# Start-up normalisation, square scratch, gain application and early split of one weight slot in a hand-synchronised two-layer kernel

A Trainium2 kernel in raw Bass, reviewed for correctness before it was run.

## The reference

~~~python
import jax, jax.numpy as jnp
from jax import lax
import numpy as np
D_MODEL = 1024
BATCH = 1
SEQ = 256
DEPTH = 2
N_A_LAYERS = DEPTH // 2
N_B_LAYERS = DEPTH - N_A_LAYERS
CONV_WIDTH = 3
D_FF = ((8 * D_MODEL // 3 + 127) // 128) * 128
HEAD_DIM = 128
N_HEADS = D_MODEL // HEAD_DIM
BLOCK_SIZE = 256
TOP_K_BLOCKS = 3
Q_CHUNK = 128
EPS = 1e-6
kernel_name = "yoco_shortconv_moba_convffn"
def rmsnorm(x, g):
    xf = x.astype(jnp.float32)
    y = xf * lax.rsqrt(jnp.mean(xf * xf, axis=-1, keepdims=True) + EPS)
    return (y * g.astype(jnp.float32)).astype(x.dtype)
def causal_dwconv(x, w):
    c = x.shape[-1]
    return lax.conv_general_dilated(
        x, w[:, None, :].astype(x.dtype), window_strides=(1,),
        padding=[(CONV_WIDTH - 1, 0)], dimension_numbers=("NWC", "WIO", "NWC"),
        feature_group_count=c)
def short_conv_mixer(h, w_in, w_conv, w_out):
    bg, cg, xv = jnp.split(h @ w_in, 3, axis=-1)
    return (bg * causal_dwconv(cg * xv, w_conv)) @ w_out
def conv_ffn(h, w_up, w_conv, b_conv, w_down):
    g, u = jnp.split(h @ w_up, 2, axis=-1)
    g = causal_dwconv(g, w_conv) + b_conv.astype(h.dtype)
    return (jax.nn.silu(g) * u) @ w_down
def alibi_slopes(n_heads):
    return jnp.asarray([2.0 ** (-8.0 * (i + 1) / n_heads) for i in range(n_heads)], dtype=jnp.float32)
def shared_kv(x, kv_norm, w_kv):
    b, s, _ = x.shape
    h = rmsnorm(x, kv_norm)
    k, v = jnp.split(h @ w_kv, 2, axis=-1)
    n_blocks = -(-s // BLOCK_SIZE)
    pad = n_blocks * BLOCK_SIZE - s
    def to_blocks(t):
        t = t.reshape(b, s, N_HEADS, HEAD_DIM).transpose(0, 2, 1, 3)
        t = jnp.pad(t, ((0, 0), (0, 0), (0, pad), (0, 0)))
        return t.reshape(b, N_HEADS, n_blocks, BLOCK_SIZE, HEAD_DIM)
    k_blocks, v_blocks = to_blocks(k), to_blocks(v)
    k_mean = jnp.mean(k_blocks.astype(jnp.float32), axis=3)
    return k_blocks, v_blocks, k_mean
def moba_attention(q, k_blocks, v_blocks, k_mean):
    b, h, s, dh = q.shape
    n_blocks = k_blocks.shape[2]
    n_chunks = s // Q_CHUNK
    k_eff = min(TOP_K_BLOCKS, n_blocks)
    scale = dh ** -0.5
    slopes = alibi_slopes(h)[None, :, None, None]
    bi = jnp.arange(b)[:, None, None, None]
    hi = jnp.arange(h)[None, :, None, None]
    offs = jnp.arange(BLOCK_SIZE, dtype=jnp.int32)
    kbs = k_eff * BLOCK_SIZE
    def chunk(c):
        start = c * Q_CHUNK
        q_c = lax.dynamic_slice_in_dim(q, start, Q_CHUNK, axis=2)
        pos_q = start + jnp.arange(Q_CHUNK, dtype=jnp.int32)
        own = start // BLOCK_SIZE
        gate = jnp.einsum("bhqd,bhnd->bhqn", q_c.astype(jnp.float32), k_mean)
        gate = jnp.where(jnp.arange(n_blocks) < own, gate, -jnp.inf)
        _, idx = lax.top_k(gate, k_eff)
        sel_valid = idx < own
        k_sel = k_blocks[bi, hi, idx]
        v_sel = v_blocks[bi, hi, idx]
        s_sel = jnp.einsum("bhqd,bhqjsd->bhqjs", q_c, k_sel).astype(jnp.float32) * scale
        dist_sel = (pos_q[None, None, :, None, None] - (idx[..., None] * BLOCK_SIZE + offs)).astype(jnp.float32)
        s_sel = jnp.where(sel_valid[..., None], s_sel - slopes[..., None] * dist_sel, -jnp.inf)
        k_own = lax.dynamic_index_in_dim(k_blocks, own, axis=2, keepdims=False)
        v_own = lax.dynamic_index_in_dim(v_blocks, own, axis=2, keepdims=False)
        s_own = jnp.einsum("bhqd,bhsd->bhqs", q_c, k_own).astype(jnp.float32) * scale
        dist_own = pos_q[:, None] - (own * BLOCK_SIZE + offs)[None, :]
        s_own = jnp.where(dist_own >= 0, s_own - slopes * dist_own.astype(jnp.float32), -jnp.inf)
        logits = jnp.concatenate([s_sel.reshape(b, h, Q_CHUNK, kbs), s_own], axis=-1)
        p = jax.nn.softmax(logits, axis=-1)
        p_sel = p[..., :kbs].reshape(b, h, Q_CHUNK, k_eff, BLOCK_SIZE).astype(q.dtype)
        p_own = p[..., kbs:].astype(q.dtype)
        return (jnp.einsum("bhqjs,bhqjsd->bhqd", p_sel, v_sel)
                + jnp.einsum("bhqs,bhsd->bhqd", p_own, v_own))
    outs = lax.map(chunk, jnp.arange(n_chunks, dtype=jnp.int32))
    return outs.transpose(1, 2, 0, 3, 4).reshape(b, h, s, dh)
def setup_inputs(seed: int = 0) -> dict:
    key = jax.random.key(seed)
    ks = jax.random.split(key, 16)
    D, F = D_MODEL, D_FF
    def nrm(k, shape, fan_in):
        return jax.random.normal(k, shape, jnp.float32) * (fan_in ** -0.5)
    def gain(k, shape):
        return 1.0 + 0.05 * jax.random.normal(k, shape, jnp.float32)
    return {
        "x": jax.random.normal(ks[0], (BATCH, SEQ, D), jnp.float32),
        "norm_mix": gain(ks[1], (DEPTH, D)),
        "norm_ffn": gain(ks[2], (DEPTH, D)),
        "ffn_w_up": nrm(ks[3], (DEPTH, D, 2 * F), D),
        "ffn_conv": nrm(ks[4], (DEPTH, CONV_WIDTH, F), CONV_WIDTH),
        "ffn_conv_b": 0.01 * jax.random.normal(ks[5], (DEPTH, F), jnp.float32),
        "ffn_w_down": nrm(ks[6], (DEPTH, F, D), F),
        "a_w_in": nrm(ks[7], (N_A_LAYERS, D, 3 * D), D),
        "a_conv": nrm(ks[8], (N_A_LAYERS, CONV_WIDTH, D), CONV_WIDTH),
        "a_w_out": nrm(ks[9], (N_A_LAYERS, D, D), D),
        "kv_norm": gain(ks[10], (D,)),
        "w_kv": nrm(ks[11], (D, 2 * D), D),
        "b_w_q": nrm(ks[12], (N_B_LAYERS, D, D), D),
        "b_w_o": nrm(ks[13], (N_B_LAYERS, D, D), D),
        "final_norm": gain(ks[14], (D,)),
    }
def reference(x, norm_mix, norm_ffn, ffn_w_up, ffn_conv, ffn_conv_b, ffn_w_down,
              a_w_in, a_conv, a_w_out, kv_norm, w_kv, b_w_q, b_w_o, final_norm):
    b, s, d = x.shape
    k_blocks = v_blocks = k_mean = None
    for i in range(DEPTH):
        h = rmsnorm(x, norm_mix[i])
        if i < N_A_LAYERS:
            x = x + short_conv_mixer(h, a_w_in[i], a_conv[i], a_w_out[i])
        else:
            j = i - N_A_LAYERS
            q = (h @ b_w_q[j]).reshape(b, s, N_HEADS, HEAD_DIM).transpose(0, 2, 1, 3)
            o = moba_attention(q, k_blocks, v_blocks, k_mean)
            x = x + o.transpose(0, 2, 1, 3).reshape(b, s, d) @ b_w_o[j]
        x = x + conv_ffn(rmsnorm(x, norm_ffn[i]), ffn_w_up[i], ffn_conv[i], ffn_conv_b[i], ffn_w_down[i])
        if i == N_A_LAYERS - 1:
            k_blocks, v_blocks, k_mean = shared_kv(x, kv_norm, w_kv)
    return rmsnorm(x, final_norm)
_drawn_inputs = setup_inputs
def setup_inputs(seed=0):
    import zlib
    import numpy as np
    out = dict(_drawn_inputs(seed))
    spreads = {}
    factors = {'ffn_conv_b': 8.0, 'kv_norm': 3.929}
    for name, (base, spread) in spreads.items():
        noise = np.random.default_rng([zlib.crc32(name.encode()), seed]).standard_normal(out[name].shape)
        drawn = base * np.exp(spread * noise) if base else spread * noise
        out[name] = __import__('jax').numpy.asarray(drawn.astype(out[name].dtype))
    for name, factor in factors.items():
        out[name] = (out[name] * factor).astype(out[name].dtype)
    return out
~~~

## The kernel before

This version passed the check below.

Parts that the change does not touch are left out, as marked.

~~~python
from contextlib import ExitStack
import concourse.bass as bass
from concourse import mybir
F32 = mybir.dt.float32
F32R = mybir.dt.float32r
ALU = mybir.AluOpType
ACT = mybir.ActivationFunctionType
AX_X = mybir.AxisListType.X
P = 128
EPS = 1e-6
RAW = 6
SPLIT = 3
MASKED = -1e30
WARM = 20
def build(nc, x, norm_mix, norm_ffn, ffn_w_up, ffn_conv, ffn_conv_b, ffn_w_down,
          a_w_in, a_conv, a_w_out, kv_norm, w_kv, b_w_q, b_w_o, final_norm, out):
    _, S, D = x.shape
    F = ffn_conv.shape[2]
    KD = D // P
    NH = D // P
    TAPS = ffn_conv.shape[1]
    UNITS = F // (2 * P)
    FT = F // P
    COLS = KD * 256
    SCALE = float(P) ** -0.5
    SLOPE = [2.0 ** (-8.0 * (h + 1) / NH) for h in range(NH)]
    assert S == 2 * P and D == 1024 and UNITS * 2 * P == F and COLS == 2 * D and UNITS % 2 == 1
    A_IN, A_B, A_OUT = 0, KD, KD + KD // 2
    FFN = [A_OUT + KD // 2, 0]
# ... lines 30 to 33 left out
    SLOTS = FFN[1] + 3 * UNITS
    TURN = 2 * 3
    assert TURN % RAW == 0 and TURN % SPLIT == 0
    TURNS = (UNITS - 3) // 2
# ... lines 38 to 49 left out
    with ExitStack() as ctx:
        def sb(name, shape, dt=F32):
            return ctx.enter_context(nc.sbuf_tensor(name, shape, dt))
        def sem(name):
            return ctx.enter_context(nc.semaphore(name))
        raw = sb("raw", [P, RAW, COLS])
        w_hi = sb("w_hi", [P, SPLIT, COLS], F32R)
        w_lo = sb("w_lo", [P, SPLIT, COLS], F32R)
        xs = sb("xs", [P, 2, D])
        hA_hi = sb("hA_hi", [P, KD, S], F32R)
        hA_lo = sb("hA_lo", [P, KD, S], F32R)
# ... lines 61 to 65 left out
        v_lo = sb("v_lo", [P, 2, D], F32R)
        kq_hi = sb("kq_hi", [P, 2, 2, 512], F32R)
        kq_lo = sb("kq_lo", [P, 2, 2, 512], F32R)
        pt_hi = sb("pt_hi", [P, 2, 384], F32R)
        pt_lo = sb("pt_lo", [P, 2, 384], F32R)
        scratch = sb("scratch", [P, 2 * D])
        gain = sb("gain", [P, D])
        dist = sb("dist", [P, 384])
        ident = sb("ident", [P, P])
        par_rows = sb("par_rows", [P, 3, P])
        a_par = sb("a_par", [P, TAPS * KD])
        f_par = sb("f_par", [P, 2, (TAPS + 1) * FT])
        sumsq = sb("sumsq", [P, 2, 2])
        msq = sb("msq", [P, 2, 2])
        rstd = sb("rstd", [P, 2])
        minus_half = sb("minus_half", [P, 1])
        mx = sb("mx", [P, 2, 2])
        nbias = sb("nbias", [P, 2, 2])
        psums = sb("psums", [P, 2, 2])
        rinv = sb("rinv", [P, 2, 2])
        normed = scratch[:].rearrange("p (t n) -> p t n", t=2)
        conv_out = scratch[:].rearrange("p (f n) -> p f n", f=KD)
        glu = scratch[:, 0:1024].rearrange("p (b e n) -> p b e n", b=2, e=2)
        logits = scratch[:, 0:768].rearrange("p (e n) -> p e n", e=2)
        opening = scratch[:, 1024:2048].rearrange("p (b n) -> p b n", b=2)
        c_sb = gain[:, 0:512]
        cx = gain[:, 512:1024].rearrange("p (e n) -> p e n", e=2)
        act_hi = kq_hi[:].rearrange("p a b n -> p (a b n)")[:, 0:1024].rearrange("p (b e n) -> p b e n", b=2, e=2)
        act_lo = kq_lo[:].rearrange("p a b n -> p (a b n)")[:, 0:1024].rearrange("p (b e n) -> p b e n", b=2, e=2)
        bank = [ctx.enter_context(nc.psum_tensor(f"proj{i}", [P, 512], F32)) for i in range(2)]
        acc = [[ctx.enter_context(nc.psum_tensor(f"acc{t}{h}", [P, 512], F32)) for h in range(2)] for t in range(2)]
        tr = [ctx.enter_context(nc.psum_tensor(f"tr{i}", [P, 512], F32)) for i in range(2)]
        landed = [sem(f"landed{r}") for r in range(RAW)]
        x_in = [sem("x_in0"), sem("x_in1")]
        gain0_in = sem("gain0_in")
        gain_in = sem("gain_in")
        par_in = sem("par_in")
        consts = sem("consts")
        zeroed = sem("zeroed")
        w_hi_ready = sem("w_hi_ready")
        w_lo_ready = sem("w_lo_ready")
        ahead_hi = sem("ahead_hi")
        ahead_lo = sem("ahead_lo")
        slot_done = sem("slot_done")
        acc_done = sem("acc_done")
        par_T = sem("par_T")
        par_ready = sem("par_ready")
        x_new = sem("x_new")
        squared = sem("squared")
        ms_part = sem("ms_part")
        ms_full = sem("ms_full")
        rstd_ready = sem("rstd_ready")
        normed_ready = sem("normed_ready")
        x_T = sem("x_T")
        opening_copied = sem("opening_copied")
# ... lines 121 to 155 left out
        AHEAD = [FFN[0] + 1, V0 + 1, FFN[1] + 1]
# ... lines 157 to 160 left out
        STAT = [0, 1, 2, 2, 3, 4]
        GAIN = [norm_mix[0], norm_ffn[0], kv_norm, norm_mix[1], norm_ffn[1], final_norm]
        HID = [(hA_hi, hA_lo), (hA_hi, hA_lo), (hA_hi, hA_lo), (hB_hi, hB_lo), (hA_hi, hA_lo)]
        LAST = [A_OUT + KD // 2 - 1, FFN[0] + 3 * UNITS - 1, O0 + KD // 2 - 1, FFN[1] + 3 * UNITS - 1]
        def step4(n, t, h):
            return 4 * n + 2 * t + h + 1
        block = ctx.enter_context(nc.Block())
        @block.sync
        def _(sp):
            def load(s, src, turn=None):
                if s >= RAW:
                    sp.wait_ge(w_lo_ready, after(s - RAW + 1, turn, TURN))
                sp.dma_start(raw[:, s % RAW, :].rearrange("p (k n) -> p k n", k=src.shape[1]), src).then_inc(landed[s % RAW], 16)
            def wide(w, c0):
                return w[:, :, bass.ds(c0, 256)]
            def ffn_loads(l, j, turn=None):
                s, at = gate_slot(l, j), after(j, turn, 2)
                load(s, wide(up_rows[l], at * 256), turn)
                load(s + 1, wide(up_rows[l], at * 256 + F), turn)
                if j:
                    load(s + 2, down_rows[l][:, bass.ds(at * 2 - 2, 2), :], turn)
            def ffn_stream(l):
                ffn_loads(l, 0)
                with sp.Fori(0, TURNS) as turn:
                    ffn_loads(l, 1, turn)
                    ffn_loads(l, 2, turn)
                for j in (UNITS - 2, UNITS - 1):
                    ffn_loads(l, j)
                load(FFN[l] + 3 * UNITS - 1, down_rows[l][:, 2 * UNITS - 2:2 * UNITS, :])
            sp.dma_start(xs[:, 0, :], x_rows[:, 0, :]).then_inc(x_in[0], 16)
            sp.dma_start(gain[:], GAIN[0].rearrange("(a n) -> a n", a=1).to_broadcast([P, D])).then_inc(gain0_in, 16)
            halves = raw[:, 0, :].rearrange("p (g k n) -> p g k n", g=2, n=256)
            for g, landing in enumerate((first_landed, landed[0])):
                sp.dma_start(halves[:, g], in_rows[:, 4 * g:4 * g + 4, D:D + 256]).then_inc(landing, 16)
                if g == 0:
                    sp.dma_start(xs[:, 1, :], x_rows[:, 1, :]).then_inc(x_in[1], 16)
            load(1, wide(in_rows, 2 * D))
            load(2, wide(in_rows, D + 256))
            sp.dma_start(par_rows[0:TAPS * KD, 0, :], a_conv[0].rearrange("t (k n) -> (t k) n", n=P)).then_inc(par_in, 16)
            for l in range(2):
                sp.dma_start(par_rows[0:TAPS * FT, 1 + l, :],
                             ffn_conv[l].rearrange("t (k n) -> (t k) n", n=P)).then_inc(par_in, 16)
                sp.dma_start(par_rows[TAPS * FT:(TAPS + 1) * FT, 1 + l, :],
                             ffn_conv_b[l].rearrange("(k n) -> k n", n=P)).then_inc(par_in, 16)
            load(3, wide(in_rows, 2 * D + 256))
# ... lines 206 to 221 left out
            for t in range(2):
                for h in range(2):
                    sp.wait_ge(normed_ready, step4(5, t, h))
                    sp.dma_start(out_rows[:, t, 512 * h:512 * h + 512],
                                 normed[:, t, 512 * h:512 * h + 512]).then_inc(stored, 16)
            sp.wait_ge(stored, 64)
        @block.gpsimd
        def _(pool):
            def root(z, t):
                pool.wait_ge(ms_full, 2 * z + t + 1)
                pool.tensor_tensor(rstd[:, t:t + 1], msq[:, t, 1:2], minus_half[:], ALU.pow).then_inc(rstd_ready, 1)
            pool.memset(ident[:], 0.0).then_inc(zeroed, 1)
            pool.memset(minus_half[:], -0.5).then_inc(zeroed, 1)
            pool.wait_ge(zeroed, 2)
            pool.affine_select(out=ident[:], in_=ident[:], compare_op=ALU.not_equal, fill=1.0, base=0,
                               pattern=[[-1, P]], channel_multiplier=1).then_inc(consts, 1)
            pool.iota(dist[:, 0:128], pattern=[[1, 128]], base=0, channel_multiplier=-1,
                      allow_small_or_imprecise_dtypes=True).then_inc(zeroed, 1)
            pool.iota(dist[:, 128:384], pattern=[[1, 256]], base=-P, channel_multiplier=-1,
                      allow_small_or_imprecise_dtypes=True).then_inc(zeroed, 1)
            pool.wait_ge(zeroed, 4)
            pool.affine_select(out=dist[:, 0:128], in_=dist[:, 0:128], compare_op=ALU.is_ge, fill=MASKED, base=0,
                               pattern=[[-1, 128]], channel_multiplier=1).then_inc(consts, 1)
            pool.affine_select(out=dist[:, 128:384], in_=dist[:, 128:384], compare_op=ALU.is_ge, fill=MASKED, base=P,
                               pattern=[[-1, 256]], channel_multiplier=1).then_inc(consts, 1)
            root(0, 0)
            root(0, 1)
            for z in range(1, 5):
                root(z, 0)
                root(z, 1)
        @block.scalar
        def _(act):
            def hi(s, turn=None):
                if s >= SLOTS or s in AHEAD:
                    return
                act.wait_ge(landed[s % RAW], after(16 * (s // RAW + 1), turn, 16))
                if s >= SPLIT:
                    act.wait_ge(slot_done, after(s - SPLIT + 1, turn, TURN))
                act.activation(split_slot(s)[0], raw[:, s % RAW, :], ACT.Copy).then_inc(w_hi_ready, 2 if s + 1 in AHEAD else 1)
            def hi_ahead(o):
                s = AHEAD[o]
                act.wait_ge(landed[s % RAW], 16 * (s // RAW + 1))
                if o == 2:
                    act.wait_ge(slot_done, O0)
                act.activation(split_slot(s)[0], raw[:, s % RAW, :], ACT.Copy).then_inc(ahead_hi, 1)
            def square(z, t, h):
                part = xs[:, t, 512 * h:512 * h + 512]
                if z == 0:
                    act.wait_ge(x_in[t], 16)
                else:
                    act.wait_ge(x_new, step4(z - 1, t, h))
                act.activation(normed[:, t, 512 * h:512 * h + 512], part, ACT.Square,
                               accum_out=sumsq[:, t, h:h + 1]).then_inc(squared, 1)
            def h_hi(n, t, h):
                act.wait_ge(x_T, step4(n, t, h))
                act.activation(HID[n][0][:, 4 * h:4 * h + 4, P * t:P * t + P],
                               tr[h][:].rearrange("p (k n) -> p k n", k=4), ACT.Copy).then_inc(h_hi_ready, 1)
            def load_gain(n):
                if n > 1:
                    act.wait_ge(normed_ready, step4(n - 1, 1, 1))
                else:
                    act.wait_ge(a_conv_done, KD)
                act.dma_start(gain[:], GAIN[n].rearrange("(a n) -> a n", a=1).to_broadcast([P, D])).then_inc(gain_in, 16)
            def boundary(r, n):
                for h in range(2):
                    square(r + 1, 0, h)
                if n < 5:
                    for h in range(2):
                        h_hi(n, 0, h)
                for h in range(2):
                    square(r + 1, 1, h)
# ... lines 293 to 296 left out
            def copy_opening(s, b, o):
                act.wait_ge(slot_done, s + b + 1)
                act.activation(opening[:, b, :], bank[b][:], ACT.Copy).then_inc(opening_copied, 1)
            def unit(l, j, turn=None):
                s, U = gate_slot(l, j), l * UNITS + j
                g = glu[:, U % 2]
# ... lines 303 to 335 left out
            def exp(h):
                e = h % 2
                act.wait_ge(nbias_ready, h + 1)
                for t, cols in ((0, slice(0, 128)), (1, slice(128, 384))):
                    act.activation(logits[:, e, cols], logits[:, e, cols], ACT.Exp, bias=nbias[:, e, t:t + 1],
                                   scale=SCALE, accum_out=psums[:, e, t:t + 1]).then_inc(exp_ready, 1)
            def kq(i):
                act.wait_ge(slot_done, KQ0 + i + 1)
                act.activation(kq_hi[:, i // 2 % 2, i % 2, :], bank[i % 2][:], ACT.Copy).then_inc(kq_hi_ready, 1)
            def v(i):
                act.wait_ge(slot_done, V0 + i + 1)
                act.activation(v_hi[:, :, 256 * i:256 * i + 256],
                               bank[i % 2][:].rearrange("p (t n) -> p t n", t=2), ACT.Copy).then_inc(v_hi_ready, 1)
            def first_half_hi():
                act.wait_ge(first_landed, 16)
                act.activation(w_hi[:, 0, 0:COLS // 2], raw[:, 0, 0:COLS // 2], ACT.Copy).then_inc(first_hi, 1)
            for h in range(2):
                square(0, 0, h)
            first_half_hi()
            for h in range(2):
                h_hi(0, 0, h)
            for h in range(2):
                square(0, 1, h)
            act.wait_ge(landed[0], 16)
            act.activation(w_hi[:, 0, COLS // 2:], raw[:, 0, COLS // 2:], ACT.Copy).then_inc(w_hi_ready, 1)
            for h in range(2):
                h_hi(0, 1, h)
            hi(1)
            hi(2)
            for i in range(KD // 2):
                if i == 0:
                    for b in range(2):
                        copy_opening(A_IN, b, 0)
                        hi(3 + b)
                    act.wait_ge(opening_T, 1)
                else:
                    act.wait_ge(slot_done, A_IN + 2 * i + 1)
                    act.wait_ge(cx_ready, i)
                act.activation(c_sb, (bank[0] if i else tr[0])[:], ACT.Copy).then_inc(c_copied, 1)
                if i:
                    hi(2 * i + 3)
# ... lines 377 to 394 left out
            for i in range(KD // 2):
                v(i)
                if i >= 2:
                    for h in range(2):
                        h_hi(3, i - 2, h)
                if i == 2:
                    load_gain(4)
                hi(V0 + i + 3)
            kq(0)
            hi(KQ0 + 3)
            for p in range(NH // 2):
                kq(2 * p + 1)
                hi(KQ0 + 2 * p + 4)
                exp(2 * p)
                exp(2 * p + 1)
                if p < NH // 2 - 1:
                    kq(2 * p + 2)
                for e in range(2):
                    act.wait_ge(probs_T, 2 * p + e + 1)
                    act.activation(pt_hi[:, e, :], tr[e][:, 0:384], ACT.Copy).then_inc(pt_hi_ready, 1)
                hi(KQ0 + 2 * p + 5)
                for e in range(2):
                    act.wait_ge(heads_out, 2 * p + e + 1)
                    act.activation(mix_hi[:, 2 * p + e, :], tr[e][:, 0:256], ACT.Copy).then_inc(mix_hi_ready, 1)
            hi_ahead(2)
            hi(O0 + 4)
            boundary(2, 4)
            ffn(1)
            boundary(3, 5)
        @block.vector
        def _(dve):
            def lo(s, turn=None):
                if s >= SLOTS or s in AHEAD:
                    return
                dve.wait_ge(w_hi_ready, after(s + 1, turn, TURN))
                whi, wlo = split_slot(s)
                dve.tensor_tensor(wlo, raw[:, s % RAW, :], whi.bitcast(F32),
                                  ALU.subtract).then_inc(w_lo_ready, 2 if s + 1 in AHEAD else 1)
            def lo_ahead(o):
                dve.wait_ge(ahead_hi, o + 1)
                whi, wlo = split_slot(AHEAD[o])
                dve.tensor_tensor(wlo, raw[:, AHEAD[o] % RAW, :], whi.bitcast(F32), ALU.subtract).then_inc(ahead_lo, 1)
            def residual(r, t, h):
                dve.wait_ge(*((slot_done, LAST[r] + 1) if t and h else (acc_done, 3 * r + 2 * t + h + 1)))
                part = xs[:, t, 512 * h:512 * h + 512]
                dve.tensor_tensor(part, part, acc[t][h][:], ALU.add).then_inc(x_new, 1)
            def mean_square(z, t):
                dve.wait_ge(squared, step4(z, t, 0))
                dve.tensor_scalar(msq[:, t, 0:1], sumsq[:, t, 0:1], 1.0 / D, EPS, ALU.mult, ALU.add).then_inc(ms_part, 1)
                dve.wait_ge(squared, step4(z, t, 1))
                dve.wait_ge(ms_part, 2 * z + t + 1)
                dve.tensor_scalar(msq[:, t, 1:2], sumsq[:, t, 1:2], 1.0 / D, msq[:, t, 0:1],
                                  ALU.mult, ALU.add).then_inc(ms_full, 1)
            def normalise(n, t):
                dve.wait_ge(*((gain_in, 16 * n) if n else (gain0_in, 16)))
                dve.wait_ge(rstd_ready, 2 * STAT[n] + t + 1)
                for h in range(2):
                    cols = slice(512 * h, 512 * h + 512)
                    dve.scalar_tensor_tensor(out=normed[:, t, cols], in0=xs[:, t, cols], scalar=rstd[:, t:t + 1],
                                             in1=gain[:, cols], op0=ALU.mult, op1=ALU.mult).then_inc(normed_ready, 1)
            def h_lo(n, t):
                for h in range(2):
                    dve.wait_ge(h_hi_ready, step4(n, t, h))
                    dve.tensor_tensor(HID[n][1][:, 4 * h:4 * h + 4, P * t:P * t + P],
                                      tr[h][:].rearrange("p (k n) -> p k n", k=4),
                                      HID[n][0][:, 4 * h:4 * h + 4, P * t:P * t + P].bitcast(F32),
                                      ALU.subtract).then_inc(h_lo_ready, 1)
            def boundary(r, n):
                residual(r, 0, 0)
                residual(r, 0, 1)
                mean_square(r + 1, 0)
                normalise(n, 0)
                residual(r, 1, 0)
                if n < 5:
                    h_lo(n, 0)
                residual(r, 1, 1)
                mean_square(r + 1, 1)
                normalise(n, 1)
                if n < 5:
                    h_lo(n, 1)
            def unit(l, j, turn=None):
                s, U = gate_slot(l, j), l * UNITS + j
                g = glu[:, U % 2]
                gate, up = bank if j else tr
                if j == 0:
                    lo(s + 2)
                    lo(s + 3)
                dve.wait_ge(tap0, after(U + 1, turn, 2))
                for back in (1, 2):
                    for e in range(2):
# ... lines 485 to 488 left out
                        dve.scalar_tensor_tensor(out=dst, in0=gate[:, 256 * e:256 * e + S - back],
                                                 scalar=f_par[:, l, bass.ds(f + (TAPS - 1 - back) * FT, 1)],
                                                 in1=dst, op0=ALU.mult, op1=ALU.add).then_inc(conv_op, 1)
                lo(s + 3 if j else s + 4, turn)
                if j:
# ... lines 494 to 496 left out
                dve.wait_ge(silu_done, after(U + 1, turn, 2))
                dve.tensor_tensor(g, g, up[:].rearrange("p (e n) -> p e n", e=2), ALU.mult).then_inc(act_full, 1)
                dve.wait_ge(act_hi_ready, after(U + 1, turn, 2))
                dve.tensor_tensor(act_lo[:, U % 2], g, act_hi[:, U % 2].bitcast(F32),
                                  ALU.subtract).then_inc(act_lo_ready, 1)
                if j:
                    lo(s + 4, turn)
# ... lines 504 to 514 left out
            def conv_a(i):
# ... lines 516 to 522 left out
                dve.tensor_tensor(cx, c_sb.rearrange("p (e n) -> p e n", e=2),
                                  (bank[1] if i else tr[1])[:].rearrange("p (e n) -> p e n", e=2),
                                  ALU.mult).then_inc(cx_ready, 1)
                dve.wait_ge(cx_ready, i + 1)
                for e in range(2):
                    f = 2 * i + e
                    tap = [a_par[:, c * KD + f:c * KD + f + 1] for c in range(TAPS)]
                    dve.tensor_scalar(conv_out[:, f, :], cx[:, e, :], tap[2], None, ALU.mult).then_inc(a_conv_op, 1)
                    dve.wait_ge(a_conv_op, 2 * f + 1)
                    dve.scalar_tensor_tensor(out=conv_out[:, f, 1:S], in0=cx[:, e, 0:S - 1], scalar=tap[1],
                                             in1=conv_out[:, f, 1:S], op0=ALU.mult, op1=ALU.add).then_inc(a_conv_op, 1)
                    dve.wait_ge(a_conv_op, 2 * f + 2)
                    dve.scalar_tensor_tensor(out=conv_out[:, f, 2:S], in0=cx[:, e, 0:S - 2], scalar=tap[0],
                                             in1=conv_out[:, f, 2:S], op0=ALU.mult, op1=ALU.add).then_inc(a_conv_done, 1)
            def gate_a(i):
                dve.wait_ge(slot_done, A_B + i + 1)
                dve.wait_ge(a_conv_done, 2 * i + 2)
                dst = conv_out[:, 2 * i:2 * i + 2, :]
                dve.tensor_tensor(dst, dst, bank[i % 2][:].rearrange("p (e n) -> p e n", e=2), ALU.mult).then_inc(gated, 1)
                dve.wait_ge(mix_hi_ready, i + 1)
                dve.tensor_tensor(mix_lo[:, 2 * i:2 * i + 2, :], dst, mix_hi[:, 2 * i:2 * i + 2, :].bitcast(F32),
                                  ALU.subtract).then_inc(mix_lo_ready, 1)
            def kq(i):
                dve.wait_ge(kq_hi_ready, i + 1)
                dve.tensor_tensor(kq_lo[:, i // 2 % 2, i % 2, :], bank[i % 2][:],
                                  kq_hi[:, i // 2 % 2, i % 2, :].bitcast(F32), ALU.subtract).then_inc(kq_lo_ready, 1)
            def v(i):
                dve.wait_ge(v_hi_ready, i + 1)
                cols = slice(256 * i, 256 * i + 256)
                dve.tensor_tensor(v_lo[:, :, cols], bank[i % 2][:].rearrange("p (t n) -> p t n", t=2),
                                  v_hi[:, :, cols].bitcast(F32), ALU.subtract).then_inc(v_lo_ready, 1)
            def row_max(h):
                e = h % 2
                dve.wait_ge(scores_ready, h + 1)
                dve.scalar_tensor_tensor(out=logits[:, e, :], in0=dist[:], scalar=SLOPE[h] / SCALE, in1=tr[e][:, 0:384],
                                         op0=ALU.mult, op1=ALU.add).then_inc(logits_ready, 1)
                dve.wait_ge(logits_ready, h + 1)
                dve.reduce_max(mx[:, e, 0:1], logits[:, e, 0:128], AX_X).then_inc(max_ready, 1)
                dve.reduce_max(mx[:, e, 1:2], logits[:, e, 128:384], AX_X).then_inc(max_ready, 1)
                dve.wait_ge(max_ready, 2 * h + 2)
                dve.tensor_scalar(nbias[:, e, :], mx[:, e, :], -SCALE, None, ALU.mult).then_inc(nbias_ready, 1)
            def normal_probs(h):
                e = h % 2
                dve.wait_ge(exp_ready, 2 * h + 2)
                dve.reciprocal(rinv[:, e, :], psums[:, e, :]).then_inc(rinv_ready, 1)
                dve.wait_ge(rinv_ready, h + 1)
                for t, cols in ((0, slice(0, 128)), (1, slice(128, 384))):
                    dve.tensor_scalar(logits[:, e, cols], logits[:, e, cols], rinv[:, e, t:t + 1], None,
                                      ALU.mult).then_inc(probs_ready, 1)
            mean_square(0, 0)
            normalise(0, 0)
            dve.wait_ge(first_hi, 1)
            dve.tensor_tensor(w_lo[:, 0, 0:COLS // 2], raw[:, 0, 0:COLS // 2], w_hi[:, 0, 0:COLS // 2].bitcast(F32),
                              ALU.subtract).then_inc(first_lo, 1)
            h_lo(0, 0)
            mean_square(0, 1)
            dve.wait_ge(w_hi_ready, 1)
            dve.tensor_tensor(w_lo[:, 0, COLS // 2:], raw[:, 0, COLS // 2:], w_hi[:, 0, COLS // 2:].bitcast(F32),
                              ALU.subtract).then_inc(w_lo_ready, 1)
            normalise(0, 1)
            h_lo(0, 1)
            lo(1)
            lo(2)
            dve.wait_ge(par_T, 1)
            dve.tensor_copy(a_par[:], acc[0][0][:, 0:TAPS * KD]).then_inc(par_ready, 1)
            for l in range(2):
                dve.tensor_copy(f_par[:, l, :], acc[1][l][:, 0:(TAPS + 1) * FT]).then_inc(par_ready, 1)
            dve.wait_ge(par_ready, 3)
            lo(3)
# ... lines 592 to 611 left out
            for i in range(KD // 2):
# ... lines 613 to 615 left out
                else:
                    h_lo(3, i - 2)
                lo(V0 + i + 3)
            kq(0)
            lo(KQ0 + 3)
            for p in range(NH // 2):
# ... lines 622 to 624 left out
                    row_max(2 * p + e)
                for e in range(2):
                    normal_probs(2 * p + e)
                if p < NH // 2 - 1:
                    kq(2 * p + 2)
                for e in range(2):
                    dve.wait_ge(pt_hi_ready, 2 * p + e + 1)
                    dve.tensor_tensor(pt_lo[:, e, :], tr[e][:, 0:384], pt_hi[:, e, :].bitcast(F32),
                                      ALU.subtract).then_inc(pt_lo_ready, 1)
                lo(KQ0 + 2 * p + 5)
                for e in range(2):
                    dve.wait_ge(mix_hi_ready, KD // 2 + 2 * p + e + 1)
                    dve.tensor_tensor(mix_lo[:, 2 * p + e, :], tr[e][:, 0:256], mix_hi[:, 2 * p + e, :].bitcast(F32),
                                      ALU.subtract).then_inc(mix_lo_ready, 1)
            lo_ahead(2)
            lo(O0 + 4)
            boundary(2, 4)
            ffn(1)
            boundary(3, 5)
        @block.tensor
        def _(pe):
            def split_matmul(dst, parts, first, last):
                (sh, sl), (mh, ml) = parts
                pe.matmul(dst, sh, mh, start=first, stop=False)
                pe.matmul(dst, sh, ml, start=False, stop=False)
                return pe.matmul(dst, sl, mh, start=False, stop=last)
            def wait_slot(s, turn=None):
                if s in AHEAD:
                    pe.wait_ge(ahead_lo, AHEAD.index(s) + 1)
                    return
                pe.wait_ge(w_lo_ready, after(s + 1, turn, TURN))
            def project(s, b, hid, e):
# ... lines 657 to 662 left out
                return last
            def project_rows(s, b, t, n=None, halfway=None):
                tok = slice(P * t, P * t + P)
                whi, wlo = split_slot(s)
                for k in range(KD):
                    if halfway and k == KD // 2:
                        halfway()
                    if n is not None and k % 4 == 0:
                        pe.wait_ge(h_lo_ready, step4(n, t, k // 4))
                    if s == 0 and k % 4 == 0 and t == 0:
                        pe.wait_ge(*((w_lo_ready, 1) if k else (first_lo, 1)))
                    w = slice(256 * k, 256 * k + 256)
                    last = split_matmul(bank[b][:, 256 * t:256 * t + 256],
# ... lines 676 to 688 left out
            def transposes(n, t):
                for h in range(2):
                    pe.wait_ge(normed_ready, step4(n, t, h))
                    if n or t:
                        pe.wait_ge(h_lo_ready, step4(n, t, h) - 2)
                    for k in range(4):
                        last = pe.transpose(tr[h][:, P * k:P * k + P],
# ... lines 696 to 737 left out
            def wide_after_opening(s, b, o):
# ... lines 739 to 743 left out
                project(s, b, hidA, 1).then_inc(slot_done, 1)
            def wide_slot(s, b, hid, turn=None):
                wait_slot(s, turn)
                for e in range(2):
                    last = project(s, b, hid, e)
                last.then_inc(slot_done, 1)
            def deep_slot(s, left, first=False, turn=None):
                wait_slot(s, turn)
                for t in range(2):
# ... lines 753 to 757 left out
            def act_pair(U):
                return [(act_hi[:, U % 2, e, :], act_lo[:, U % 2, e, :]) for e in range(2)]
            hidA, hidB = HID[0], HID[3]
            def gate_up(l, j, turn=None):
                s, U = gate_slot(l, j), l * UNITS + j
                pe.wait_ge(conv_op, after(4 * U, turn, 8))
                wide_slot(s, 0, hidA, turn)
                pe.wait_ge(act_full, after(U, turn, 2))
                wide_slot(s + 1, 1, hidA, turn)
            def down(l, j, turn=None):
                U = l * UNITS + j - 1
                pe.wait_ge(act_lo_ready, after(U + 1, turn, 2))
                deep_slot(gate_slot(l, j) + 2, act_pair(U), first=(j == 1), turn=turn)
            def ffn(l, n, next_n):
                open_rows(FFN[l], n)
                for b in range(2):
                    wide_after_opening(gate_slot(l, 1) + b, b, l + 1)
                pe.wait_ge(x_new, 4 * (2 * l + 1))
                down(l, 1)
                with pe.Fori(0, TURNS) as turn:
                    for j in (2, 3):
                        gate_up(l, j, turn)
                        down(l, j, turn)
                j = UNITS - 1
                U = l * UNITS + j
                gate_up(l, j)
                finish(gate_slot(l, j) + 2, act_pair(U - 1), (act_lo_ready, U), act_pair(U), (act_lo_ready, U + 1), next_n)
            pe.wait_ge(consts, 1)
            for _ in range(WARM):
                pe.matmul(acc[0][1][:, 0:P], ident[:], ident[:], start=True, stop=True)
            transposes(0, 0)
            for _ in range(WARM // 2):
                pe.matmul(acc[0][1][:, 0:P], ident[:], ident[:], start=True, stop=True)
            project_rows(0, 0, 0, 0, lambda: transposes(0, 1))
            project_rows(0, 0, 1, 0).then_inc(slot_done, 1)
            wait_slot(1)
            project_rows(1, 1, 0)
            project_rows(1, 1, 1).then_inc(slot_done, 1)
            pe.wait_ge(par_in, 16 * 5)
            R0, R1 = TAPS * KD, (TAPS + 1) * FT
            pe.transpose(acc[0][0][:, 0:R0], par_rows[0:R0, 0, :], ident[0:R0, 0:R0])
            for l in range(2):
                last = pe.transpose(acc[1][l][:, 0:R1], par_rows[0:R1, 1 + l, :], ident[0:R1, 0:R1])
            last.then_inc(par_T, 1)
            for b in range(2):
# ... lines 803 to 808 left out
            for i in range(KD // 2):
                pe.wait_ge(*[(c_copied, KD // 2), (cx_ready, KD // 2)][i] if i < 2 else (gated, i - 1))
                wide_slot(A_B + i, i % 2, hidA)
            pe.wait_ge(par_ready, 3)
# ... lines 813 to 828 left out
            pe.wait_ge(v_lo_ready, 4)
            pe.wait_ge(h_lo_ready, step4(3, 1, 1))
            wide_slot(KQ0 + 1, 1, hidB)
            def scores(h):
# ... lines 833 to 836 left out
                K = (kq_hi[:, par, 0, 256 * e:256 * e + 256], kq_lo[:, par, 0, 256 * e:256 * e + 256])
                Q = (kq_hi[:, par, 1, 256 * e:256 * e + 256], kq_lo[:, par, 1, 256 * e:256 * e + 256])
                split_matmul(tr[e][:, 0:P], ([q[:, 0:P] for q in Q], [k[:, 0:P] for k in K]), True, True)
                split_matmul(tr[e][:, P:3 * P], ([q[:, P:2 * P] for q in Q], K), True, True).then_inc(scores_ready, 1)
            def transpose_probs(h):
                e = h % 2
# ... lines 843 to 846 left out
            def weigh(h):
                e = h % 2
                pe.wait_ge(pt_lo_ready, h + 1)
                V = [[v[:, t, P * h:P * h + P] for v in (v_hi, v_lo)] for t in range(2)]
                split_matmul(tr[e][:, 0:256], (V[0], (pt_hi[:, e, 0:256], pt_lo[:, e, 0:256])), True, False)
                split_matmul(tr[e][:, P:256], (V[1], (pt_hi[:, e, 256:384], pt_lo[:, e, 256:384])),
                             False, True).then_inc(heads_out, 1)
            for p in range(NH // 2 - 1):
                sK, sQ = KQ0 + 2 * p + 2, KQ0 + 2 * p + 3
# ... lines 856 to 861 left out
                wait_slot(sQ)
                project(sQ, 1, hidB, 0)
                transpose_probs(2 * p)
                transpose_probs(2 * p + 1)
                project(sQ, 1, hidB, 1).then_inc(slot_done, 1)
                weigh(2 * p)
                weigh(2 * p + 1)
            p = NH // 2 - 1
            wait_slot(O0)
            pe.wait_ge(x_new, 8)
            pe.wait_ge(mix_lo_ready, KD // 2 + 2)
            for e in range(2):
                accumulate(O0, mix_pair(0), 0, e, first=(e == 0))
            scores(2 * p)
            scores(2 * p + 1)
            for e in range(2):
                last = accumulate(O0, mix_pair(0), 1, e, first=(e == 0))
            last.then_inc(slot_done, 1)
            wait_slot(O0 + 1)
# ... lines 881 to 892 left out
_INS = ["x", "norm_mix", "norm_ffn", "ffn_w_up", "ffn_conv", "ffn_conv_b", "ffn_w_down", "a_w_in", "a_conv",
        "a_w_out", "kv_norm", "w_kv", "b_w_q", "b_w_o", "final_norm"]
def kernel(**inputs):
# ... lines 896 to 900 left out
    for name in _INS:
        a = np.ascontiguousarray(inputs[name])
        arrays[f"in_{name}"] = a
        args.append(nc.dram_tensor(f"in_{name}", a.shape, mybir.dt.from_np(a.dtype), kind="ExternalInput").ap())
    args.append(nc.dram_tensor("out", arrays["in_x"].shape, F32, kind="ExternalOutput").ap())
# ... lines 906 to 908 left out
~~~

## The change

The change shortens the critical path at kernel start and at each residual boundary. The first norm gain is loaded as one row and spread over all partitions by a K=1 matmul with a vector of ones, while the first half of x is loaded in two pieces. Square results nobody reads go to idle PSUM accumulators instead of `normed`, so VectorE can multiply by the gain while the row statistics are still being computed. The ScalarE half of the split of weight slot `FFN[1] + 1` is moved ahead of the last attention softmax, and there are fewer warm-up matmuls.

~~~diff
--- before.py
+++ after.py
@@ -10,9 +10,8 @@
 EPS = 1e-6
 RAW = 6
 SPLIT = 3
 MASKED = -1e30
-WARM = 20
 def build(nc, x, norm_mix, norm_ffn, ffn_w_up, ffn_conv, ffn_conv_b, ffn_w_down,
           a_w_in, a_conv, a_w_out, kv_norm, w_kv, b_w_q, b_w_o, final_norm, out):
     _, S, D = x.shape
     F = ffn_conv.shape[2]
@@ -71,8 +70,9 @@
         scratch = sb("scratch", [P, 2 * D])
         gain = sb("gain", [P, D])
         dist = sb("dist", [P, 384])
         ident = sb("ident", [P, P])
+        ones = sb("ones", [1, P])
         par_rows = sb("par_rows", [P, 3, P])
         a_par = sb("a_par", [P, TAPS * KD])
         f_par = sb("f_par", [P, 2, (TAPS + 1) * FT])
         sumsq = sb("sumsq", [P, 2, 2])
@@ -95,11 +95,13 @@
         bank = [ctx.enter_context(nc.psum_tensor(f"proj{i}", [P, 512], F32)) for i in range(2)]
         acc = [[ctx.enter_context(nc.psum_tensor(f"acc{t}{h}", [P, 512], F32)) for h in range(2)] for t in range(2)]
         tr = [ctx.enter_context(nc.psum_tensor(f"tr{i}", [P, 512], F32)) for i in range(2)]
         landed = [sem(f"landed{r}") for r in range(RAW)]
-        x_in = [sem("x_in0"), sem("x_in1")]
-        gain0_in = sem("gain0_in")
+        x0_in = [sem("x0_in_a"), sem("x0_in_b")]
+        x1_in = sem("x1_in")
         gain_in = sem("gain_in")
+        gain0_spread = sem("gain0_spread")
+        gained = sem("gained")
         par_in = sem("par_in")
         consts = sem("consts")
         zeroed = sem("zeroed")
         w_hi_ready = sem("w_hi_ready")
@@ -186,15 +188,14 @@
                     ffn_loads(l, 2, turn)
                 for j in (UNITS - 2, UNITS - 1):
                     ffn_loads(l, j)
                 load(FFN[l] + 3 * UNITS - 1, down_rows[l][:, 2 * UNITS - 2:2 * UNITS, :])
-            sp.dma_start(xs[:, 0, :], x_rows[:, 0, :]).then_inc(x_in[0], 16)
-            sp.dma_start(gain[:], GAIN[0].rearrange("(a n) -> a n", a=1).to_broadcast([P, D])).then_inc(gain0_in, 16)
+            for h in range(2):
+                sp.dma_start(xs[:, 0, 512 * h:512 * h + 512], x_rows[:, 0, 512 * h:512 * h + 512]).then_inc(x0_in[h], 16)
+            sp.dma_start(xs[:, 1, :], x_rows[:, 1, :]).then_inc(x1_in, 16)
             halves = raw[:, 0, :].rearrange("p (g k n) -> p g k n", g=2, n=256)
             for g, landing in enumerate((first_landed, landed[0])):
                 sp.dma_start(halves[:, g], in_rows[:, 4 * g:4 * g + 4, D:D + 256]).then_inc(landing, 16)
-                if g == 0:
-                    sp.dma_start(xs[:, 1, :], x_rows[:, 1, :]).then_inc(x_in[1], 16)
             load(1, wide(in_rows, 2 * D))
             load(2, wide(in_rows, D + 256))
             sp.dma_start(par_rows[0:TAPS * KD, 0, :], a_conv[0].rearrange("t (k n) -> (t k) n", n=P)).then_inc(par_in, 16)
             for l in range(2):
@@ -231,16 +232,17 @@
                 pool.wait_ge(ms_full, 2 * z + t + 1)
                 pool.tensor_tensor(rstd[:, t:t + 1], msq[:, t, 1:2], minus_half[:], ALU.pow).then_inc(rstd_ready, 1)
             pool.memset(ident[:], 0.0).then_inc(zeroed, 1)
             pool.memset(minus_half[:], -0.5).then_inc(zeroed, 1)
-            pool.wait_ge(zeroed, 2)
+            pool.memset(ones[:], 1.0).then_inc(zeroed, 1)
+            pool.wait_ge(zeroed, 3)
             pool.affine_select(out=ident[:], in_=ident[:], compare_op=ALU.not_equal, fill=1.0, base=0,
                                pattern=[[-1, P]], channel_multiplier=1).then_inc(consts, 1)
             pool.iota(dist[:, 0:128], pattern=[[1, 128]], base=0, channel_multiplier=-1,
                       allow_small_or_imprecise_dtypes=True).then_inc(zeroed, 1)
             pool.iota(dist[:, 128:384], pattern=[[1, 256]], base=-P, channel_multiplier=-1,
                       allow_small_or_imprecise_dtypes=True).then_inc(zeroed, 1)
-            pool.wait_ge(zeroed, 4)
+            pool.wait_ge(zeroed, 5)
             pool.affine_select(out=dist[:, 0:128], in_=dist[:, 0:128], compare_op=ALU.is_ge, fill=MASKED, base=0,
                                pattern=[[-1, 128]], channel_multiplier=1).then_inc(consts, 1)
             pool.affine_select(out=dist[:, 128:384], in_=dist[:, 128:384], compare_op=ALU.is_ge, fill=MASKED, base=P,
                                pattern=[[-1, 256]], channel_multiplier=1).then_inc(consts, 1)
@@ -265,13 +267,15 @@
                     act.wait_ge(slot_done, O0)
                 act.activation(split_slot(s)[0], raw[:, s % RAW, :], ACT.Copy).then_inc(ahead_hi, 1)
             def square(z, t, h):
                 part = xs[:, t, 512 * h:512 * h + 512]
-                if z == 0:
-                    act.wait_ge(x_in[t], 16)
+                if z:
+                    act.wait_ge(x_new, step4(z - 1, t, h))
                 else:
-                    act.wait_ge(x_new, step4(z - 1, t, h))
-                act.activation(normed[:, t, 512 * h:512 * h + 512], part, ACT.Square,
+                    act.wait_ge(*((x1_in, 16) if t else (x0_in[h], 16)))
+                    if t or h:
+                        act.wait_ge(squared, 2 * t + h)
+                act.activation((acc[t][h] if z else acc[0][0])[:], part, ACT.Square,
                                accum_out=sumsq[:, t, h:h + 1]).then_inc(squared, 1)
             def h_hi(n, t, h):
                 act.wait_ge(x_T, step4(n, t, h))
                 act.activation(HID[n][0][:, 4 * h:4 * h + 4, P * t:P * t + P],
@@ -348,15 +352,15 @@
                                bank[i % 2][:].rearrange("p (t n) -> p t n", t=2), ACT.Copy).then_inc(v_hi_ready, 1)
             def first_half_hi():
                 act.wait_ge(first_landed, 16)
                 act.activation(w_hi[:, 0, 0:COLS // 2], raw[:, 0, 0:COLS // 2], ACT.Copy).then_inc(first_hi, 1)
-            for h in range(2):
-                square(0, 0, h)
+            act.dma_start(gain[0:1, :], GAIN[0].rearrange("(a n) -> a n", a=1)).then_inc(gain_in, 16)
+            for t in range(2):
+                for h in range(2):
+                    square(0, t, h)
+            h_hi(0, 0, 0)
             first_half_hi()
-            for h in range(2):
-                h_hi(0, 0, h)
-            for h in range(2):
-                square(0, 1, h)
+            h_hi(0, 0, 1)
             act.wait_ge(landed[0], 16)
             act.activation(w_hi[:, 0, COLS // 2:], raw[:, 0, COLS // 2:], ACT.Copy).then_inc(w_hi_ready, 1)
             for h in range(2):
                 h_hi(0, 1, h)
@@ -404,8 +408,10 @@
             hi(KQ0 + 3)
             for p in range(NH // 2):
                 kq(2 * p + 1)
                 hi(KQ0 + 2 * p + 4)
+                if p == NH // 2 - 1:
+                    hi_ahead(2)
                 exp(2 * p)
                 exp(2 * p + 1)
                 if p < NH // 2 - 1:
                     kq(2 * p + 2)
@@ -415,9 +421,8 @@
                 hi(KQ0 + 2 * p + 5)
                 for e in range(2):
                     act.wait_ge(heads_out, 2 * p + e + 1)
                     act.activation(mix_hi[:, 2 * p + e, :], tr[e][:, 0:256], ACT.Copy).then_inc(mix_hi_ready, 1)
-            hi_ahead(2)
             hi(O0 + 4)
             boundary(2, 4)
             ffn(1)
             boundary(3, 5)
@@ -444,31 +449,49 @@
                 dve.wait_ge(squared, step4(z, t, 1))
                 dve.wait_ge(ms_part, 2 * z + t + 1)
                 dve.tensor_scalar(msq[:, t, 1:2], sumsq[:, t, 1:2], 1.0 / D, msq[:, t, 0:1],
                                   ALU.mult, ALU.add).then_inc(ms_full, 1)
+            def apply_gain(n, t, h):
+                dve.wait_ge(gain_in, 16 * (n + 1))
+                cols = slice(512 * h, 512 * h + 512)
+                dve.tensor_tensor(normed[:, t, cols], xs[:, t, cols], gain[:, cols], ALU.mult).then_inc(gained, 1)
             def normalise(n, t):
-                dve.wait_ge(*((gain_in, 16 * n) if n else (gain0_in, 16)))
                 dve.wait_ge(rstd_ready, 2 * STAT[n] + t + 1)
                 for h in range(2):
                     cols = slice(512 * h, 512 * h + 512)
-                    dve.scalar_tensor_tensor(out=normed[:, t, cols], in0=xs[:, t, cols], scalar=rstd[:, t:t + 1],
-                                             in1=gain[:, cols], op0=ALU.mult, op1=ALU.mult).then_inc(normed_ready, 1)
+                    if n in (0, 3):
+                        dve.wait_ge(*((gain_in, 16 * 4) if n else (gain0_spread, h + 1)))
+                        dve.scalar_tensor_tensor(out=normed[:, t, cols], in0=xs[:, t, cols], scalar=rstd[:, t:t + 1],
+                                                 in1=gain[:, cols] if n else acc[1][h][:],
+                                                 op0=ALU.mult, op1=ALU.mult).then_inc(normed_ready, 1)
+                    else:
+                        dve.wait_ge(gained, step4([1, 2, 4, 5].index(n), t, h))
+                        dve.tensor_scalar(normed[:, t, cols], normed[:, t, cols], rstd[:, t:t + 1], None,
+                                          ALU.mult).then_inc(normed_ready, 1)
+            def h_lo_half(n, t, h):
+                dve.wait_ge(h_hi_ready, step4(n, t, h))
+                dve.tensor_tensor(HID[n][1][:, 4 * h:4 * h + 4, P * t:P * t + P],
+                                  tr[h][:].rearrange("p (k n) -> p k n", k=4),
+                                  HID[n][0][:, 4 * h:4 * h + 4, P * t:P * t + P].bitcast(F32),
+                                  ALU.subtract).then_inc(h_lo_ready, 1)
             def h_lo(n, t):
                 for h in range(2):
-                    dve.wait_ge(h_hi_ready, step4(n, t, h))
-                    dve.tensor_tensor(HID[n][1][:, 4 * h:4 * h + 4, P * t:P * t + P],
-                                      tr[h][:].rearrange("p (k n) -> p k n", k=4),
-                                      HID[n][0][:, 4 * h:4 * h + 4, P * t:P * t + P].bitcast(F32),
-                                      ALU.subtract).then_inc(h_lo_ready, 1)
+                    h_lo_half(n, t, h)
             def boundary(r, n):
-                residual(r, 0, 0)
-                residual(r, 0, 1)
+                for h in range(2):
+                    residual(r, 0, h)
+                    dve.wait_ge(x_new, step4(r, 0, h))
+                    apply_gain(n, 0, h)
                 mean_square(r + 1, 0)
                 normalise(n, 0)
                 residual(r, 1, 0)
+                dve.wait_ge(x_new, step4(r, 1, 0))
+                apply_gain(n, 1, 0)
                 if n < 5:
                     h_lo(n, 0)
                 residual(r, 1, 1)
+                dve.wait_ge(x_new, step4(r, 1, 1))
+                apply_gain(n, 1, 1)
                 mean_square(r + 1, 1)
                 normalise(n, 1)
                 if n < 5:
                     h_lo(n, 1)
@@ -570,17 +593,18 @@
                     dve.tensor_scalar(logits[:, e, cols], logits[:, e, cols], rinv[:, e, t:t + 1], None,
                                       ALU.mult).then_inc(probs_ready, 1)
             mean_square(0, 0)
             normalise(0, 0)
+            mean_square(0, 1)
+            h_lo_half(0, 0, 0)
             dve.wait_ge(first_hi, 1)
             dve.tensor_tensor(w_lo[:, 0, 0:COLS // 2], raw[:, 0, 0:COLS // 2], w_hi[:, 0, 0:COLS // 2].bitcast(F32),
                               ALU.subtract).then_inc(first_lo, 1)
-            h_lo(0, 0)
-            mean_square(0, 1)
+            h_lo_half(0, 0, 1)
+            normalise(0, 1)
             dve.wait_ge(w_hi_ready, 1)
             dve.tensor_tensor(w_lo[:, 0, COLS // 2:], raw[:, 0, COLS // 2:], w_hi[:, 0, COLS // 2:].bitcast(F32),
                               ALU.subtract).then_inc(w_lo_ready, 1)
-            normalise(0, 1)
             h_lo(0, 1)
             lo(1)
             lo(2)
             dve.wait_ge(par_T, 1)
@@ -630,14 +654,15 @@
                 for e in range(2):
                     dve.wait_ge(pt_hi_ready, 2 * p + e + 1)
                     dve.tensor_tensor(pt_lo[:, e, :], tr[e][:, 0:384], pt_hi[:, e, :].bitcast(F32),
                                       ALU.subtract).then_inc(pt_lo_ready, 1)
+                if p == NH // 2 - 1:
+                    lo_ahead(2)
                 lo(KQ0 + 2 * p + 5)
                 for e in range(2):
                     dve.wait_ge(mix_hi_ready, KD // 2 + 2 * p + e + 1)
                     dve.tensor_tensor(mix_lo[:, 2 * p + e, :], tr[e][:, 0:256], mix_hi[:, 2 * p + e, :].bitcast(F32),
                                       ALU.subtract).then_inc(mix_lo_ready, 1)
-            lo_ahead(2)
             lo(O0 + 4)
             boundary(2, 4)
             ffn(1)
             boundary(3, 5)
@@ -771,9 +796,9 @@
             def ffn(l, n, next_n):
                 open_rows(FFN[l], n)
                 for b in range(2):
                     wide_after_opening(gate_slot(l, 1) + b, b, l + 1)
-                pe.wait_ge(x_new, 4 * (2 * l + 1))
+                pe.wait_ge(squared, step4(2 * l + 1, 1, 1))
                 down(l, 1)
                 with pe.Fori(0, TURNS) as turn:
                     for j in (2, 3):
                         gate_up(l, j, turn)
@@ -782,13 +807,18 @@
                 U = l * UNITS + j
                 gate_up(l, j)
                 finish(gate_slot(l, j) + 2, act_pair(U - 1), (act_lo_ready, U), act_pair(U), (act_lo_ready, U + 1), next_n)
             pe.wait_ge(consts, 1)
-            for _ in range(WARM):
-                pe.matmul(acc[0][1][:, 0:P], ident[:], ident[:], start=True, stop=True)
+            def warm(count):
+                for _ in range(count):
+                    pe.matmul(acc[0][1][:, 0:P], ident[:], ident[:], start=True, stop=True)
+            warm(4)
+            pe.wait_ge(gain_in, 16)
+            for h in range(2):
+                pe.matmul(acc[1][h][:], ones[:], gain[0:1, 512 * h:512 * h + 512],
+                          start=True, stop=True).then_inc(gain0_spread, 1)
             transposes(0, 0)
-            for _ in range(WARM // 2):
-                pe.matmul(acc[0][1][:, 0:P], ident[:], ident[:], start=True, stop=True)
+            warm(8)
             project_rows(0, 0, 0, 0, lambda: transposes(0, 1))
             project_rows(0, 0, 1, 0).then_inc(slot_done, 1)
             wait_slot(1)
             project_rows(1, 1, 0)
@@ -867,9 +897,9 @@
                 weigh(2 * p)
                 weigh(2 * p + 1)
             p = NH // 2 - 1
             wait_slot(O0)
-            pe.wait_ge(x_new, 8)
+            pe.wait_ge(squared, step4(2, 1, 1))
             pe.wait_ge(mix_lo_ready, KD // 2 + 2)
             for e in range(2):
                 accumulate(O0, mix_pair(0), 0, e, first=(e == 0))
             scores(2 * p)
~~~

## The check

The check is the build for the chip, then a run in the instruction-level simulator with its race detector on. The run must end, and the outputs must be finite and agree with the reference within bounds. The ways it can end:

A. it passes
B. a data race: two accesses to the same memory (SBUF, PSUM or DRAM) that nothing orders, a PSUM bank conflict among them
C. a semaphore race: a wait that different increments can meet, or an increment or clear that is not ordered with a wait and can change what the wait sees
D. deadlock or hang: instructions wait on each other for ever, whether the build finds the cycle, the simulator stops, or the run times out
E. NaN or inf turns up in an output or on the way
F. wrong values: finite, but they differ from the reference by more than the check allows
G. a read of memory that was never written or still holds another tile's data, or an access out of bounds
H. the build refuses the kernel: no space, an operand or instruction that the hardware rules do not allow, or a check of the builder such as low-precision accumulation
I. the chip stops the program with an error

## The review, before the run

**Accumulator banks as Square scratch (highest risk).**
- For z>0, ScalarE writes `acc[t][h]` after `act.wait_ge(x_new, step4(z - 1, t, h))`. That increment comes from the residual that read the same bank.
- The next writers must then wait for the squares. `down(l, 1)` waits `squared >= step4(2 * l + 1, 1, 1)`, which is 8 for z=1 and 16 for z=3. The O projection waits `step4(2, 1, 1)` = 12 for z=2. Both match four increments per z, and both stand where the old `x_new` waits stood.
- For z=0, all four squares share `acc[0][0]`, serialised by `act.wait_ge(squared, 2 * t + h)`.
- The parameter transpose into that bank comes after PE waits on `h_lo_ready` for t=1, which descends from the fourth square.
- Warm matmuls use only `acc[0][1]`, and the gain uses `acc[1][h]`. Each accumulator is a full 2 KiB bank, so the z=0 squares, the warm matmuls and the gain spread do not share one.

**Gain spread.**
- `ones` is set before `consts` reaches 1, because Pool waits `zeroed` 3 first. The iotas raise `zeroed` to 5, and the second wait is 5.
- PE waits `gain_in` 16. Its two matmuls have K=1, M=128, N=512 in F32, so each fills one bank. VectorE waits `gain0_spread` h+1.
- `scalar_tensor_tensor` then has one PSUM tensor input, which the Trainium skill's PSUM page allows.
- The parameter transposes overwrite `acc[1][l]` only after `transposes(0, 1)` has waited for all four `normed_ready`.
- `c_sb` and `cx` overwrite `gain` after ScalarE and VectorE have observed PE progress past the spread.

**`gain_in` counts.** Loads n=0 to 5 give 16 to 96. `apply_gain` waits 16(n+1), and n=3 waits 64. Each later load waits on `normed_ready` of n-1, or on `a_conv_done` for n=1, so two gain loads never overlap.

**`normed` written earlier by VectorE.**
- `apply_gain(n, t, h)` follows the residual's `acc_done` or `slot_done` wait. A finished accumulator needs every `mix_lo` or `act_lo`, so earlier users of `scratch` (conv, glu, logits) have finished.
- `gained` rises in t,h order, four per boundary. The index in `[1, 2, 4, 5]` gives 1..16, and `normalise` waits the exact value.
- `xs` is read after an explicit `x_new` wait.

**Start order.**
- VectorE does `mean_square(0,1)`, `h_lo_half(0,0,0)`, the first `w_lo` half, `h_lo_half(0,0,1)`, then `normalise(0,1)`.
- PE runs k=0..3, then `transposes(0, 1)` needs `normed_ready` 3 and 4 and `h_lo_ready` 1 and 2. All of these come from VectorE without any later PE work.
- ScalarE's second weight half waits only on `landed[0]`. There is no cycle.

**`hi_ahead(2)` moved (least trusted, since `split_slot` is omitted).**
- Numbers: O0 = 61, FFN[1] = 65, so the slot is 66.
- Its load waits `w_lo_ready` >= 61, reached by `lo(60)` at p=1. The landing wait at p=3 therefore cannot block itself.
- The `slot_done` >= O0 wait is already met by `kq(7)`.
- The destination is not shown. Its wait fits `hB`, last read by the final Q projection. Were it the `kq` buffers, scores 6 and 7 would race. However, `act_hi` aliases `kq_hi` while V0+1 is staged, so `kq` is unlikely.
- `lo_ahead(2)` still precedes `lo(O0 + 4)`, whose double increment releases `raw` slot 0 for reuse.

**Space.** The visible buffers, with the five hidden ones taken as 8 KiB each, come to about 211.5 kB per partition. `ones` adds 512 B, for about 212.0 kB. The Trainium skill's SBUF page gives about 208 KiB usable, which is 212,992 B. The fit is tight but holds.

**Numerics.** (x·gain)·rstd only reorders fp32 products. Multiplying by 1.0 in an F32 matmul preserves the gain. With one key block, the top-k choice has no effect. `x0_in`, `x1_in` and all rows of `xs` are covered.

A 86%, B 5%, C 1%, D 2%, E 0.5%, F 1.5%, G 1%, H 2.5%, I 0.5%.
Forecast: A.

## The result

The version passed the check.

## Why

The earlier version passed the same check, so only the changed lines need explaining. No variant with a part left out was run, so every slip named below is marked "not run".

**Square output in PSUM.** For z > 0, ScalarE writes `acc[t][h]` only after `act.wait_ge(x_new, step4(z - 1, t, h))`, which the residual that read that bank increments. For z = 1, 2 and 3 the next writer is PE; after z = 4 nothing writes the banks again.
- `pe.wait_ge(squared, step4(2 * l + 1, 1, 1))` asks for 8 (l = 0) and 16 (l = 1). The O projection asks for `step4(2, 1, 1)` = 12.
- Four squares per z make these exactly the ends of z = 1, 3 and 2.
- The old `x_new` waits name the residual's read, not the square's write to the bank. As far as the printed lines show, the order would still have followed by a longer way: VectorE waits for all four squares of z in `mean_square` before it makes the increments of `act_lo_ready` or `mix_lo_ready` that PE also waits for (not run). The `squared` waits state the order directly.

**Start-up banks.** The z = 0 squares all use `acc[0][0]`. The warm matmuls use `acc[0][1]` and the gain spread uses `acc[1][h]`. Using `acc[t][h]` for z = 0 as well would have put squares on the warm-up and gain banks, with nothing to order them against the first warm-up matmuls or the spread (not run). The waits `squared >= 2 * t + h` give 1, 2 and 3 between the four writes.

**Gain spread.** `ones` is written before `consts` reaches 1, since Pool waits `zeroed` 3 first. PE then waits `gain_in` 16, and VectorE waits `gain0_spread`, h + 1. The parameter transposes reuse `acc[0][0]` and `acc[1][l]` after `transposes(0, 1)` has waited for `normed_ready` 4. All four squares and all four reads of the spread gain come before that. The second `zeroed` wait had to rise from 4 to 5. Left at 4, one iota could have been unfinished when `affine_select` read `dist` (not run).

**`gain_in`.** The first load now uses this semaphore, so load n ends at 16(n + 1), which is what `apply_gain` and the 64 for n = 3 ask for. Waiting 16n could have let the multiply read what `gain` held before load n landed: for n = 1 that includes `c_sb` and `cx`, which share the buffer (not run).

**In-place `normed`.** `apply_gain` reads `xs` after an explicit `x_new` wait. `normalise` waits for `gained` at `step4([1, 2, 4, 5].index(n), t, h)`, which runs 1 to 16. Using n itself as the index would have made the first wait too high: `normalise(1, 0)` would want 5 when only 2 had come. VectorE would then block itself (not run).

**Start order.** PE reaches `transposes(0, 1)` halfway through `project_rows(0, 0, 0, ...)`. It needs `normed_ready` 3 and 4 and `h_lo_ready` 1 and 2. VectorE issues `normalise(0, 1)` after both `h_lo_half` calls for t = 0, and before its wait on `w_hi_ready`. None of this needs later PE work, so there is no cycle.

**Moved split of slot `FFN[1] + 1`.** Its `slot_done` wait of `O0` is already met by `kq(7)`. `lo_ahead(2)` still precedes `lo(O0 + 4)`, whose increment of 2 releases the raw buffer.

**Not settled.** The body of `split_slot` is not printed, so the destination of the early split is inferred from its wait. `finish`, `accumulate` and `open_rows` are likewise known only by their calls and waits. The pass shows that the check found nothing wrong there, not by how much they are safe.

## On a chip

A simulator pass does not show that the fp32 matmul of `ones` with the gain row returns the gain bit for bit on silicon, nor that the fewer warm-up matmuls save time; both points rest on the code alone. The same-engine hazard in the new two-step `normed` update is covered by the `x_new` and `gained` waits: the Trainium skill's page "VectorE: DVE Perf Modes" says that without a semaphore a VectorE instruction can read its predecessor's result stale on a chip.

## The review in hindsight

The forecast was right. The step that it ranked as the highest risk was the match of counts for the accumulator banks: "8 for z=1 and 16 for z=3. The O projection waits `step4(2, 1, 1)` = 12 for z=2." It followed each bank from residual to square to the next PE write, and then separated the z = 0 case by bank.

The start-up order and the `gained` indices were also worked out with numbers.

One real gap is in the paragraph on `normed`. It lists "conv, glu, logits" as the earlier users of `scratch` but not `opening`, which views `scratch[:, 1024:2048]`, the half that `apply_gain(n, 1, h)` overwrites. The same argument covers it: the opening's results feed the first unit or the convolution, and these feed the finished accumulator. The review did not say so.

The least-trusted place, the moved `hi_ahead(2)`, was argued from its wait and from an alias. That was as far as the printed lines allow.

## What to carry to other kernels

When a dead output is moved into an idle buffer, find that buffer's next writer and raise its wait from the old last reader to the new last writer, as the `x_new` waits became `squared` waits here. When one more producer increments a shared semaphore, recount every later wait on it, as with `zeroed` and `gain_in`. When one VectorE instruction is split into two through memory, put a semaphore wait between them. Check a start-up or opening trip apart from the steady case, since its banks may have other users.
